# A change to a kernel

A Trainium2 kernel in raw Bass. Each change is traced through the code before it is run; then its result is given, and at the end why.

## The inputs

From the reference program:

~~~python
D_MODEL = 2048
BATCH = 1
SEQ = 256
DEPTH = 1
HEAD_DIM = 64
Q_BLOCK = 128
A_GROUPS = ((128, 1), (512, 4), (2048, 16))
A_HEADS_PER_GROUP = 4
A_HEADS = A_HEADS_PER_GROUP * len(A_GROUPS)
B_HEADS = 8
B_KV_HEADS = 2
B_WINDOW = 128
C_HEADS = 12
C_KV_HEADS = 2
CMP_BLOCK = 32
CMP_STRIDE = 16
CMP_HIDDEN = 256
SLC_BLOCK = 64
SLC_TOPK = 16
C_WINDOW = 512
N_BRANCHES = 3
D_FF = 5632
RMS_EPS = 1e-6
NEG_INF = -1e30
A_OUT = A_HEADS_PER_GROUP * HEAD_DIM
B_OUT = B_HEADS * HEAD_DIM
C_OUT = C_HEADS * HEAD_DIM
A_QKV_COLS = 3 * A_HEADS * HEAD_DIM
B_Q_COLS = B_HEADS * HEAD_DIM
B_KV_COLS = 2 * B_KV_HEADS * HEAD_DIM
C_Q_COLS = C_HEADS * HEAD_DIM
C_KV_COLS = 6 * C_KV_HEADS * HEAD_DIM
C_GATE_COLS = 3 * C_HEADS
GATE_COLS = N_BRANCHES * D_MODEL
IN_COLS = A_QKV_COLS + B_Q_COLS + B_KV_COLS + C_Q_COLS + C_KV_COLS + C_GATE_COLS + GATE_COLS
DEPTH_2 = 2
GRID_W = 64
D_MIX = D_MODEL
N_MIXERS = 4
D_GROUP = D_MIX // N_MIXERS
N_NA_HEADS = D_GROUP // HEAD_DIM
def setup_inputs(seed=0):
    out = dict(first_inputs(seed))
    for name, value in second_inputs(seed + 1).items():
        if name != "x":
            out[name + "_2"] = value
    return out
def setup_inputs(seed=0):
    import zlib
    import numpy as np
    out = dict(_drawn_inputs(seed))
    spreads = {}
    factors = {'qk_gain': 3.149,
     'sinks': 8.0,
     'cmp_pos': 8.0,
     'ffn2_norm': 2.83,
     'norm_g_2': 8.0,
     'b_ada_2': 7.006,
     'na_rel_bias_2': 8.0,
     'conv_b_2': 8.0,
     'conv_ln_g_2': 8.0,
     'conv_ln_b_2': 8.0,
     'final_g_2': 5.523}
    for name, (base, spread) in spreads.items():
        noise = np.random.default_rng([zlib.crc32(name.encode()), seed]).standard_normal(out[name].shape)
        drawn = base * np.exp(spread * noise) if base else spread * noise
        out[name] = __import__('jax').numpy.asarray(drawn.astype(out[name].dtype))
    for name, factor in factors.items():
        out[name] = (out[name] * factor).astype(out[name].dtype)
    return out
~~~

## The kernel

This version passes the check below. Parts that the changes do not touch are left out, as marked.

~~~python
from contextlib import ExitStack
from math import prod
import numpy as np
import concourse.bass as bass
from concourse import mybir
F32 = mybir.dt.float32
F32R = mybir.dt.float32r
ALU = mybir.AluOpType
ACT = mybir.ActivationFunctionType
AXX = mybir.AxisListType.X
P = 128
S = 256
TT = S // P
D = 2048
DC = D // P
FF = 5632
FC = FF // P
DH = 64
EPS = 1e-6
W2 = 2 * P
KC = 4
SLAB = KC * W2
RING = 4
SPLIT_FFN, SPLIT_MIX = 4, 3
WN, WK = 512, 2
# ... lines 26 to 32 stand in the diff
PROJ, GATES, BRANCH, OUTG = 18, 24, 24, D // WN
BR_SLABS = 4 + 8 + 16
MIX_SLABS = 4 * PROJ + 4 + 8 + 4 * GATES + BR_SLABS + 8 * OUTG
MIX_GROUPS = PROJ + 1 + GATES + BRANCH + OUTG
PIECE = 26
LAY_SLABS, LAY_GROUPS = 4 * PIECE + 4 + 8 * OUTG, PIECE + 4 + OUTG
S_F1, S_MIX = 0, FFN_SLABS
S_F2 = S_MIX + MIX_SLABS
S_LAY = [S_F2 + FFN_SLABS, S_F2 + FFN_SLABS + LAY_SLABS]
S_END = S_LAY[1] + LAY_SLABS
G_F1, G_MIX = 0, FFN_GROUPS
G_F2 = G_MIX + MIX_GROUPS
G_LAY = [G_F2 + FFN_GROUPS, G_F2 + FFN_GROUPS + LAY_GROUPS]
G_END = G_LAY[1] + LAY_GROUPS
X_READY = [G_F1, G_MIX, G_F2, G_LAY[0], G_LAY[1], G_END]
def bank_pairs():
    pairs = []
    for first, groups, ups in ((G_F1, FFN_GROUPS, GU_GROUPS), (G_MIX, MIX_GROUPS, 0), (G_F2, FFN_GROUPS, GU_GROUPS),
                               (G_LAY[0], LAY_GROUPS, 0), (G_LAY[1], LAY_GROUPS, 0)):
        start = 1 - pairs[-1] if pairs else 0
        pairs += [1 - start] * ups + [(start + i) % 2 for i in range(groups - ups)]
    return pairs
PAIR = bank_pairs()
ADA_GROUPS, ADA_LOADS = 12, 96
ADA_AT = [12 + m * 236 // ADA_LOADS for m in range(ADA_LOADS)]
NORMED = {0: (0, 2, 0), 1: (2, 2, 0), 2: (4, 2, 0), 3: (6, 2, 1), 4: (8, 2, 1), 5: (10, 2, 1),
          9: (12, 2, 2), 10: (14, 2, 2), 11: (16, 1, 3), 12: (17, 2, 4), 13: (19, 2, 4), 14: (21, 2, 4),
          16: (23, 1, 5), 17: (24, 1, 5)}
VALUES = {6: (0, 2), 7: (2, 2), 8: (4, 2), 11: (6, 1), 16: (7, 1), 17: (8, 1)}
CMP_GROUP = 15
A_COLS, B_Q, C_Q, C_KV = 2304, 2304, 3072, 3840
CGATE0, GATE0 = 4608, 4644
NEG = 1e33
def slopes(n):
    return [float(v) for v in np.float32(2.0) ** (np.float32(-8.0) * np.arange(1, n + 1, dtype=np.float32) / np.float32(n))]
SL_A, SL_B, SL_C = slopes(12), slopes(8), slopes(12)
CONST, _at = {}, 0
for _name, _w in (("ident", P), ("ones", P), ("blocks", P), ("eps", 1),
                  ("dist", 5 * S), ("cdist", 2 * NCMP), ("cmask", 2 * NCMP),
                  ("cos", S), ("sin", S), ("rot", P), ("dpos", 2 * S), ("dneg", 2 * S),
                  ("dft", 2 * P), ("dcos", 2 * S), ("dsin", 2 * S), ("wmask", DH)):
    CONST[_name] = (_at, _at + _w)
    _at += _w
CONST_COLS = _at
PIECES = (10, 11, 2, 3, 4, 6, 7, 8, 0, 1, 5, 9, 12)
OUT_ORDER = ((0, 0, 4), (1, 0, 4), (0, 4, 8), (1, 4, 8), (2, 0, 8), (3, 0, 8))
OUT_DONE = (12, 16, 24, 32)
GATE_AT = (5, 9, 21, 29)
BASE_END, MIX_END = CONST["eps"][1], CONST["cmask"][1]
def constant_table():
    c = np.zeros((P, CONST_COLS), np.float32)
    def put(name, value):
        a, b = CONST[name]
        c[:value.shape[0], a:b] = value
    p = np.arange(P)
    put("ident", np.eye(P))
    put("ones", np.ones((P, P)))
    put("blocks", (p[:, None] // DH == p[None, :] // DH).astype(float))
    put("eps", np.full((P, 1), EPS))
    t = np.arange(S)
    d = t[:, None] - t[None, :]
    def tiles(keep, dist=d):
        m = np.where(keep, dist, NEG)
        return m[P:, :]
    put("dist", np.concatenate([tiles((d >= 0) & (d <= 128)), tiles((d >= 0) & (d % 4 == 0)),
                                tiles((d >= 0) & (d % 16 == 0)), tiles((d >= 0) & (d <= 127)),
                                tiles(d >= 0)], axis=1))
    dc = t[:, None] - (CMP_STRIDE * np.arange(NCMP) + CMP_END)[None, :]
    put("cdist", np.concatenate([np.where(dc >= 0, dc, NEG)[:P], np.where(dc >= 0, dc, NEG)[P:]], 1))
    put("cmask", np.concatenate([(dc >= 0)[:P], (dc >= 0)[P:]], 1).astype(float))
    half = DH // 2
    inv = np.float32(10000.0) ** (-np.arange(half, dtype=np.float32) / np.float32(half))
    ang = (t.astype(np.float32)[:, None] * inv[None, :]).astype(np.float64)
    put("cos", np.cos(ang).T[p % half])
    put("sin", np.sin(ang).T[p % half])
    rot = np.zeros((P, P))
    for m in range(P):
        first = m % DH < half
        rot[m + half if first else m - half, m] = -1.0 if first else 1.0
# ... lines 112 to 120 left out
    put("dsin", np.concatenate([-n * np.sin(a)[:P], -n * np.sin(a)[P:]], 1))
    col = p % DH
    start = np.clip(col - 8, 0, DH - 16)
    kc = np.arange(DH)
    put("wmask", np.where((kc[None] >= start[:, None]) & (kc[None] < start[:, None] + 16), 0.0, -1e30))
    return c
PARAM_TILES = [
    [("ffn1_norm", 16), ("mix_norm", 16), ("ffn2_norm", 16), ("cmp_pos", 32), ("qk_gain", 6)],
    [("norm_g_2", 32), ("b_ada_2", 96)],
    [("conv_w_2a", 124)], [("conv_w_2b", 124)],
    [("conv_b_2", 8), ("conv_ln_g_2", 8), ("conv_ln_b_2", 8), ("c_2", 16)],
]
PCOL, _at = {}, 0
for _tile in PARAM_TILES:
    for _name, _w in _tile:
        PCOL[_name] = _at
        _at += _w
PARAMS = _at
SCR = 2 * SLAB
AT = 2 * SLAB
SILU = AT + 2 * FC * S
ADA_RING = SILU + 2 * WN
ADA_ACC = ADA_RING + 2 * SLAB
QK, VN = 0, 25 * S
GT = VN + TT * 9 * P
SQ, LN, RS, VRAW = GT, GT + 1024, GT + 2048, GT + 3072
CRAW, CBLK, CHID = GT + 4096, GT + 4608, GT + 5568
CTMP = CHID + 4 * 2 * NCMP
W2C = GT + 8192
OT = GT + 48 * S
T1 = 384
EW = T1 + 3 * S
EB = OT + 12 * S
PT = EB + 2 * EW
DIST = PT + 9 * P
LQ, LV = 0, 16 * S
FX = LV + 2 * TT * 4 * P
LG = FX + 4 * S
CT = LG + 16 * S
UPAD = CT + 8 * S
UW = S + TAPS - 1
CY = UPAD + 4 * UW
NB = CY + 4 * S
LSQ = NB + 48 * DH
LT1, LT2 = LSQ + 1024, LSQ + 2048
LEB = LT2 + 1024
LPT = LEB + 2048
TAP0, TAPN = 5, 8
GATED = NB
LATE_AT = SILU
UN = DIST + MIX_END - BASE_END
LNX = LPT
YRS = LPT + 512
LGT = 8192
MSP = GT + 16 * S
GATE_B, FINAL_B, DIAG, OTMP, RES = 0, 8192, CT, LG, CY
assert YRS + S <= LATE_AT and OTMP + 2 * WN <= FINAL_B and FINAL_B + D <= CT and DIAG + 2 * WN <= UPAD
assert RES + TT * D <= LSQ
assert LATE_AT + CONST_COLS - MIX_END <= UN and ADA_ACC + 2 * WN <= UN
class Signal:
    def __init__(self, handle, marks, final):
        self.handle, self.marks, self.final, self.n = handle, marks, final, 0
    def mark(self, *key):
        key = key[0] if len(key) == 1 else key
        self.n += 1
        self.marks[key] = self.n
        return self.handle, 1
    def after(self, *key):
        key = key[0] if len(key) == 1 else key
        return self.handle, self.marks[key] if self.final else 1
def build(nc, a, out, const, marks, final):
    ctx = ExitStack()
    with ctx:
        def sb(name, shape):
            return ctx.enter_context(nc.sbuf_tensor(name, shape, F32))
        def sbr(name, shape):
            return ctx.enter_context(nc.sbuf_tensor(name, shape, F32R))
        def sem(name):
            return ctx.enter_context(nc.semaphore(name))
# ... lines 200 to 205 stand in the diff
        par = sb("params", [P, PARAMS])
        mod = sb("mod", [P, 2, 48])
        ascale = sb("ascale", [P, 2, DC])
# ... lines 209 to 214 stand in the diff
        logit = sb("logit_b", [P, 4, 8])
        negmax = sb("negmax", [P, 2, 6])
        den = sb("den", [P, 2, 6])
        rden = sb("rden", [P, 2, 6])
        gn = sb("gn", [P, TT, 36])
# ... lines 220 to 226 stand in the diff
        ws = over("split_slabs", [P, SPLIT_FFN, 2, SLAB], F32R, 0)
        narrow_ws = over("narrow_split_slabs", [P, SPLIT_MIX, 2, SLAB], F32R, SHIFT)
        u_at = SHIFT + 3 * 2 * SLAB
        U = over("U", [P, UN], F32, u_at)
        ats = over("act_split", [P, 2, FC * S], F32R, u_at + AT)
        osp = over("heads_split", [P, 2, 12, S], F32R, u_at + QK)
        msp = over("merged_split", [P, 2, DC, S], F32R, u_at + MSP)
        ps = ctx.enter_context(nc.psum_tensor("ps", [P, 8, 512], F32))
        def u(start, *shape):
            v = U[0:shape[0], start:start + prod(shape[1:])]
            if len(shape) == 3:
                v = v.rearrange("p (a b) -> p a b", a=shape[1])
            if len(shape) == 4:
                v = v.rearrange("p (a b c) -> p a b c", a=shape[1], b=shape[2])
            return v
        def cst(name, rows=P):
            lo, hi = CONST[name]
            if hi <= BASE_END:
                return base[0:rows, lo:hi]
            at = DIST + lo - BASE_END if hi <= MIX_END else LATE_AT + lo - MIX_END
            return U[0:rows, at:at + hi - lo]
        def pcol(name, j=0, n=1):
            return par[:, PCOL[name] + j:PCOL[name] + j + n]
        ident, ones, blocks, eps = cst("ident"), cst("ones"), cst("blocks"), cst("eps")
        lnx = u(LNX, P, S)
        lgt, w2 = u(LGT, P, 3, 32), u(W2C, P, 2, 2, DH)
        y = u(SCR, P, TT, D)
        yrs = u(YRS, P, S)
        merged = u(GT, P, 48, S)
        qk, vn = u(QK, P, 25, S), u(VN, P, TT, 9, P)
        oT = u(OT, P, 12, S)
        ebufs = {"mix": u(EB, P, 2, EW), "na": u(LEB, P, 2, 1024), "ret": u(LEB, P, 2, 1024)}
        pts = {"mix": u(PT, P, 9 * P), "na": u(LPT, P, 4 * P)}
        lq, lv = u(LQ, P, 16, S), u(LV, P, 2 * TT, 4, P)
        lgate, cT, cy = u(LG, P, 16, S), u(CT, P, 8, S), u(CY, P, 4, S)
        upad, fx = u(UPAD, P, 4, UW), u(FX, P, 4, S)
        nbias = u(NB, P, 8, 6, DH)
        const_in, gain_in, par_in, mix_in, late_in, small_in, final_in, out_done, bias_in = (sem(n) for n in (
            "const_in", "gain_in", "par_in", "mix_in", "late_in", "small_in", "final_in", "out_done", "bias_in"))
        x_in = [sem(f"x_in{b}") for b in range(4)]
        slab_in = [sem(f"slab_in{k}") for k in range(RING)]
        ada_in = [sem(f"ada_in{k}") for k in range(2)]
        slab_done = sem("slab_done")
        evacuated = sem("evacuated")
        silu_done = sem("silu_done")
        hi_done, lo_pool, lo_vec = sem("hi_done"), sem("lo_pool"), sem("lo_vec")
        act_hi, act_lo = sem("act_hi"), sem("act_lo")
        act_turned = sem("act_turned")
        ada_step, ada_load, ada_red = sem("ada_step"), sem("ada_load"), sem("ada_red")
        h_ready, turned, squared, mean_done, root_done, rstd_ready, scaled, rounded = (signal(n) for n in (
            "h_ready", "x_turned", "squared", "mean_done", "root_done", "rstd_ready", "scaled", "rounded"))
        heads_ready, merged_ready = signal("heads_ready"), signal("merged_ready")
        pt_done = signal("params_transposed")
        pe_out = signal("small_products")
        pool_out = signal("masked_bias")
        act_out = signal("act_results")
        vec_out = signal("vector_results")
        part_done = signal("branch_part")
        scores, biased, expd, probs = (signal(n) for n in ("scores", "biased", "exponentials", "probs"))
        ptr, ptc, pv, o_out = (signal(n) for n in ("probs_transposed", "probs_copied", "values_summed", "heads_out"))
        slabs = []
        def rows(w, chunk0, n):
            return w.rearrange("(c p) n -> p c n", p=P)[:, chunk0:chunk0 + n, :]
        plain = set()
        def stage_view(n, chunks, cols):
            return stage[:, n % RING, 0:chunks * cols].rearrange("p (c w) -> p c w", c=chunks)
        def quarters(w, col, split=True):
            for k in range(DC // KC):
                n = len(slabs)
                slabs.append([(stage_view(n, KC, W2), rows(w, k * KC, KC)[:, :, col:col + W2])])
                if not split:
                    plain.add(n)
        def paired_heads(w, col, per, j0):
            for k in range(DC // KC):
                n = len(slabs)
                view = stage_view(n, KC, W2)
                src = rows(w, k * KC, KC)[:, :, col:col + 2 * per * DH].rearrange("p c (g j d) -> p c g j d", g=2, j=per)
                slabs.append([(view[:, :, (2 * j + g) * DH:(2 * j + g + 1) * DH], src[:, :, g, j0 + j, :])
# ... lines 305 to 317 left out
        def stream():
# ... lines 319 to 335 left out
            for w, per, kc_ in ((a["w_branch_b"][0], 4, 4), (a["w_branch_c"][0], 6, 3)):
                src = w.rearrange("(g j d) n -> g d j n", g=2, j=per)
                for k in range(D // W2):
# ... lines 339 to 345 left out
            for l in range(2):
# ... lines 347 to 349 left out
                for w in (a["w_fft_2"][l], a["conv_w_pw_2"][l]):
                    for k in range(2):
                        n = len(slabs)
                        slabs.append([(stage_view(n, KC, W2), rows(w, 0, KC)[:, :, k * W2:(k + 1) * W2])])
                        plain.add(n)
# ... lines 355 to 365 left out
        nth, nth_pool, nth_vec, slot, before, _user, _k = {}, {}, {}, {}, {}, {}, 0
# ... lines 367 to 393 left out
        def slab_part(n, which, width=SLAB):
# ... lines 395 to 404 left out
        def turn_bank(r, b, half):
            return ps[:, (6 if r == 2 or b % 2 == 0 else 4) + half, :].rearrange("p (c s) -> p c s", c=2)
# ... lines 407 to 411 left out
        def segment(T, bank, col, ecol, n, q, k, half, **more):
            return dict(T=T, bank=bank, col=col, ecol=ecol, n=n, q=q, k=k, half=half, **more)
        def block_of(T, col, n, val):
            return dict(T=T, col=col, n=n, v=val)
        def finish(units, name):
            for i, un in enumerate(units):
# ... lines 418 to 421 left out
                for T in range(TT):
                    mine = [b for b in un["blocks"] if b["T"] == T]
                    for b in mine:
                        b["first"], b["last"] = b is mine[0], b is mine[-1]
            return units
        def units_mix():
            units = []
            for hh in range(4):
                half, c = hh % 2, [(4 * g + hh) // 2 for g in range(3)]
                vcols = slice(half * DH, half * DH + DH)
                segs = [segment(0, 4, g * P, g * P, P, qk[:, c[g], :], qk[:, 6 + c[g], :], half, dist=dist_of(g, 0), slope=SL_A[4 * g + hh])
                        for g in range(3)]
                segs += [segment(1, 5 + g // 2, (g % 2) * S, T1 + g * S, S, qk[:, c[g], :], qk[:, 6 + c[g], :], half, dist=dist_of(g, 1),
# ... lines 435 to 437 left out
                units.append(dict(segs=segs, blocks=blks, half=half, out=oT[:, hh // 2, :],
                                  softmax=[dict(col=0, n=384), dict(col=T1, n=768)]))
            for hh in range(8):
# ... lines 441 to 445 left out
                units.append(dict(segs=segs, blocks=blks, half=g, out=oT[:, 2 + j, :], sink=hh,
                                  softmax=[dict(col=0, n=P + 1), dict(col=T1, n=S + 1)]))
            for hh in range(12):
# ... lines 449 to 462 left out
                units.append(dict(segs=segs, blocks=blks + cmps, half=g, out=oT[:, 6 + j, :], gate=hh, softmax=soft))
            return finish(units, ("mix",))
        def units_na(l):
            units = []
            for hh in range(8):
                half, c = hh % 2, hh // 2
                vcols = slice(half * DH, half * DH + DH)
                segs = [segment(T, 4 + T, 0, 512 * T, S, lq[:, c, :], lq[:, 4 + c, :], half,
                                nbias=nbias[:, hh, 2 - 2 * T:6 - 2 * T, :].rearrange("p a b -> p (a b)")) for T in range(TT)]
                blks = [block_of(T, 512 * T + kb * P, P, lv[:, kb, c, vcols]) for T in range(TT) for kb in range(TT)]
                units.append(dict(segs=segs, blocks=blks, half=half, out=cT[:, c, :],
                                  softmax=[dict(col=0, n=S), dict(col=512, n=S)]))
            return finish(units, ("na", l))
        def units_ret(l):
            units = []
            for hh in range(8):
                half, c = hh % 2, hh // 2
                vcols = slice(half * DH, half * DH + DH)
                segs = [segment(st, 4 + st, 0, st * S, S, lq[:, 12 + c, :], lq[:, 8 + c, :], half) for st in range(TT)]
                units.append(dict(segs=segs, blocks=[], half=half, head=hh, out=cT[:, 4 + c, :],
# ... lines 483 to 510 left out
        def _(sp):
# ... lines 512 to 548 left out
            for l in range(2):
                for n in range(S_LAY[l], S_LAY[l] + LAY_SLABS):
                    load(n)
                    k = n - S_LAY[l] - 6
                    if k == 0:
                        sp.wait_ge(*(h_ready.after("cat", 0, 2) if l else rstd_ready.after(3)))
# ... lines 555 to 558 left out
            sp.dma_start(u(FINAL_B, P, D), a["final_g_2"].unsqueeze(0).partition_broadcast(P)).then_inc(final_in, 16)
            for T in range(TT):
                for k in range(2):
                    cols = slice(k * (D // 2), (k + 1) * (D // 2))
                    sp.wait_ge(*vec_out.after("res", 2 * T + k))
                    sp.dma_start(out[0, T * P:(T + 1) * P, cols], u(RES, P, TT, D)[:, T, cols]).then_inc(out_done, 16)
            sp.wait_ge(out_done, 64)
        @block.gpsimd
        def _(pool):
# ... lines 568 to 571 left out
            for n in range(S_END):
# ... lines 573 to 585 left out
                for l in range(2):
                    if n == S_LAY[l] + 4:
# ... lines 588 to 590 left out
                        for k in range(4):
                            rows_ = u(NB, P, 48, DH)[:, 12 * k:12 * k + 12, :]
                            nc.gpsimd.tensor_tensor(rows_, rows_, mask, ALU.add).then_inc(*pool_out.mark(l, k))
        @block.tensor
        def _(pe):
# ... lines 596 to 599 left out
            def split_passes(bank, n, moving, first, last, chunks=KC, width=W2, col0=0, outs=2):
                w = [slab_part(n, i, chunks * width).rearrange("p (c w) -> p c w", c=chunks) for i in range(2)]
                pe.wait_ge(hi_done, nth[n])
                for c in range(outs):
                    for kk in range(chunks):
                        for i in range(2):
                            at = col0 + c * P
                            mm(bank[:, c * S:(c + 1) * S], w[0][:, kk, at:at + P], moving(kk, i),
                               start=first and c == 0 and kk == 0 and i == 0, stop=False)
# ... lines 609 to 627 left out
            def wide_passes(pair, n, stationary, first, last):
                w = [slab_part(n, i).rearrange("p (c w) -> p c w", c=WK) for i in range(2)]
                pe.wait_ge(hi_done, nth[n])
                for kk in range(WK):
                    for T in range(TT):
                        for i in range(2):
                            mm(ps[:, 2 * pair + T, :], stationary(kk, i)[:, T * P:(T + 1) * P], w[0][:, kk, :],
                               start=first and kk == 0 and i == 0, stop=False)
# ... lines 636 to 782 left out
            def scores_of(un):
# ... lines 784 to 786 left out
                for seg in segs:
                    rows_ = slice(seg["half"] * DH, seg["half"] * DH + DH)
# ... lines 789 to 800 left out
            def values_of(un):
                pe.wait_ge(*ptc.after(un["key"]))
                for i, b in sorted(enumerate(un["blocks"]), key=lambda ib: ib[1]["T"]):
                    last = mm(ps[un["half"] * DH:(un["half"] + 1) * DH, 3, b["T"] * P:(b["T"] + 1) * P],
                              b["v"], un["pT"][0:b["n"], i * P:(i + 1) * P], start=b["first"], stop=b["last"])
                last.then_inc(*pv.mark(un["key"]))
            def decayed_values(un):
                pe.wait_ge(*biased.after(un["key"]))
                pe.wait_ge(*o_out.after(un["before"]))
                r0, hh = un["half"] * DH, un["head"]
# ... lines 811 to 814 left out
            first = units_mix()
# ... lines 816 to 819 left out
            for step in range(len(first) + 1):
                if step < len(first):
                    scores_of(first[step])
                if step < GATES:
                    product(gg + 1 + step, sA + 4 * step, midway=first[step - 1] if step else None)
                else:
                    transposes_of(first[-1])
                if 0 < step < len(first):
                    values_of(first[step - 1])
            g, n = gg + 1 + GATES, sA + 4 * GATES
            pe.wait_ge(*heads_ready.after(0))
            for _k in range(4):
                for half in range(2):
                    pe.wait_ge(evacuated, g - 1)
                    last = split_passes(acc(g), n, chunks_of(osp, 0, 2), True, True, chunks=2, width=512, col0=half * W2)
                    last.then_inc(*((slab_done, 1) if half == 1 else part_done.mark(g)))
                    g += 1
                n += 1
            values_of(first[-1])
# ... lines 839 to 968 left out
        def _(act):
            fn = nc.scalar.activation
            def chained(ins, *key):
                ins.then_inc(*act_out.mark(*key))
                act.wait_ge(*act_out.after(*key))
# ... lines 974 to 1000 left out
            def rstd_of(r):
                act.wait_ge(*mean_done.after(r))
                fn(root[:, r % 2, :], meansq[:, r % 2, :], ACT.Sqrt, bias=eps, scale=1.0 / D).then_inc(*root_done.mark(r))
# ... lines 1004 to 1014 left out
            def silu(f, j, s0, r):
                act.wait_ge(slab_done, s0 + 16 * j + 8)
                act.wait_ge(*rstd_ready.after(r))
                if f + j > 0:
                    act.wait_ge(act_turned, GU_GROUPS * f + j)
                for T in range(TT):
                    last = fn(u(SILU, P, TT, WN)[:, T, :], ps[:, 2 * gate_acc(f) + T, :], ACT.Silu, scale=rstd[:, r, T:T + 1])
# ... lines 1022 to 1065 left out
            for p in range(PROJ + 1):
# ... lines 1067 to 1076 left out
                if q in NORMED:
# ... lines 1078 to 1080 left out
                    chained(fn(u(LN + (q % 2) * 512, P, n * S), ps[:, 5, 0:n * S], ACT.Ln, bias=eps, scale=1.0 / DH), "pln", q)
# ... lines 1082 to 1103 left out
            chained(fn(kcs[:, 1, :], ps[:, 5, 0:NCMP], ACT.Ln, bias=eps, scale=1.0 / DH), "kcln")
# ... lines 1105 to 1126 left out
            first = units_mix()
            act.wait_ge(*vec_out.after("qk", PROJ - 1))
            act.wait_ge(*vec_out.after("kc"))
            for step in range(len(first) + 1):
                n = sA + 4 * step
                round_upto(n + 2)
                if step == len(first):
                    for k in range(5):
                        if k == 0:
                            act.wait_ge(*scores.after(first[-1]["key"]))
                            act.wait_ge(*o_out.after(first[-3]["key"]))
                        fn(osp[:, 0, 2 * k:2 * k + 2, :], oT[:, 2 * k:2 * k + 2, :], ACT.Copy).then_inc(*rounded.mark("heads", k))
                if step > 0:
                    p = step - 1
                    act.wait_ge(slab_done, n)
                    fn(merged[:, 2 * p:2 * p + 2, :], acc(gg + 1 + p), ACT.Exp, scale=-1.0).then_inc(*act_out.mark("gexp", p))
                if step < len(first):
                    round_upto(n + 3)
                    exps(first[step])
                    round_upto(n + 4)
                if step > 0:
                    pt_copies(first[step - 1])
            n = sA + 4 * GATES
            round_upto(n + 6)
            act.wait_ge(*o_out.after(first[-1]["key"]))
# ... lines 1152 to 1164 left out
            for l in range(2):
# ... lines 1166 to 1171 left out
                na, ret = units_na(l), units_ret(l)
                for p in range(PIECE + 1):
                    round_upto(s0 + min(4 * p + 2, 4 * PIECE))
                    q = p - 1
                    if q in (2, 3) or q >= 18:
                        act.wait_ge(slab_done, s0 + 4 * q + 4)
                        if q - 1 == 2 or q - 1 >= 18:
                            act.wait_ge(evacuated, g0 + q)
                        fn(u(LT2, P, 512), acc(g0 + q), ACT.Tanh, scale=0.5).then_inc(*act_out.mark("lexp", l, q))
                    round_upto(s0 + min(4 * p + 3, 4 * PIECE))
                    if 10 <= p < 18:
                        exps(na[p - 10])
                    if q in (9, 10) or q in (15, 16):
                        v = q - 1
                        which, c0 = (0 if v < 10 else 1), 2 * (v % 2)
                        act.wait_ge(*pe_out.after("lvt", l, v))
                        for c in range(2):
                            last = fn(lv[:, 2 * which:2 * which + 2, c0 + c, :],
                                      ps[:, 7, c * S:(c + 1) * S].rearrange("p (t c) -> p t c", t=TT), ACT.Copy)
                        last.then_inc(*act_out.mark("lv", l, v))
                    if 10 < p <= 18:
                        round_upto(s0 + 4 * p + 4)
                        pt_copies(na[p - 11])
                    if 18 <= p < 26:
                        hh = p - 18
                        act.wait_ge(*vec_out.after("dexp", l, hh))
                        fn(ebufs["ret"][:, hh % 2, 512:1024], ebufs["ret"][:, hh % 2, 512:1024], ACT.Exp).then_inc(*act_out.mark("dec", l, hh))
                    if 20 <= p < 24:
                        act.wait_ge(*pe_out.after("fy", l, p - 20))
                        fn(fx[:, p - 20, :], ps[:, 7, 0:S], ACT.Copy).then_inc(*act_out.mark("fy", l, p - 20))
                    if p == 22:
                        act.wait_ge(*vec_out.after("centred", l))
                        fn(u(LSQ, P, 1024), u(CY, P, 1024), ACT.Square).then_inc(*act_out.mark("ysq", l))
                    if p == 23:
                        act.wait_ge(*pe_out.after("var", l))
                        chained(fn(lnx, ps[:, 1, 0:S], ACT.Ln, bias=eps, scale=1.0 / 512), "yln", l)
                        fn(yrs, lnx, ACT.Exp, scale=-0.5).then_inc(*act_out.mark("yrs", l))
                    if p == 24:
                        act.wait_ge(*vec_out.after("yaff", l))
                        fn(u(CY, P, 1024), u(CY, P, 1024), ACT.Silu).then_inc(*act_out.mark("csilu", l))
                act.wait_ge(slab_done, s0 + 4 * PIECE)
                act.wait_ge(*vec_out.after("gated", l, 0))
                def cat_hi(c):
                    fn(hx[:, 0, 4 + 2 * c:6 + 2 * c, :], cT[:, 2 * c:2 * c + 2, :], ACT.Copy).then_inc(*rounded.mark("cat", l, c))
                cat_hi(0)
                cat_hi(1)
                act.wait_ge(*o_out.after("ret", l, 7))
                for c in range(2):
                    fn(u(LSQ + 512 * c, P, 512), u(CT + (4 + 2 * c) * S, P, 512), ACT.Square).then_inc(*act_out.mark("rsq", l, c))
                for c in range(2):
                    act.wait_ge(*pe_out.after("rstat", l, c))
                    fn(u(LT1 + 512 * c, P, 512), ps[:, 6 + c, :], ACT.Ln, bias=eps, scale=1.0 / DH).then_inc(*act_out.mark("rln", l, c))
                for c in range(2):
                    act.wait_ge(*act_out.after("rln", l, c))
                    fn(u(LT1 + 512 * c, P, 512), u(LT1 + 512 * c, P, 512), ACT.Exp, scale=-0.5).then_inc(*act_out.mark("rrs", l, c))
                round_upto(s0 + 4 * PIECE + 4)
                for c in range(2):
                    act.wait_ge(*vec_out.after("gated", l, 1 + c))
                    cat_hi(2 + c)
                n = s0 + 4 * PIECE + 4
                for i in range(8 * OUTG):
                    round_upto(n + min(i + 4, 8 * OUTG - 1))
                    for p in range(OUTG):
                        if i == GATE_AT[p]:
                            act.wait_ge(*pe_out.after("gate_b", l, p))
                            fn(u(GATE_B, P, D)[:, p * WN:(p + 1) * WN], ps[:, 6 + p % 2, :], ACT.Copy).then_inc(*act_out.mark("gate_b", l, p))
                        if p < 3 and i == OUT_DONE[p] + 2:
                            squares(4 + l, p)
                round_upto(s0 + LAY_SLABS - 1)
            squares(5, 3)
            rstd_of(5)
        @block.vector
        def _(dve):
            v = nc.vector
            def chained(ins, *key):
                ins.then_inc(*vec_out.mark(*key))
                dve.wait_ge(*vec_out.after(*key))
            def mean(r):
# ... lines 1250 to 1257 stand in the diff
                    m = 4 * b + 2 * half
                    if shift is not None:
                        t = u(LSQ + 512 * half, P, 2, S)
                        if b > 0 and half == 0:
                            dve.wait_ge(*h_ready.after(r, b - 1))
                        for c in range(2):
                            last = v.tensor_scalar(t[:, c, :], turn_bank(r, b, half)[:, c, :], gain[:, m + c:m + c + 1],
                                                   shift[:, m + c:m + c + 1], ALU.mult, ALU.add)
                        chained(last, "shifted", r, b, half)
                        last = v.tensor_tensor(hx[:, 1, m:m + 2, :], t, hx[:, 0, m:m + 2, :].bitcast(F32), ALU.subtract)
                    else:
                        for c in range(2):
                            last = v.scalar_tensor_tensor(hx[:, 1, m + c, :], turn_bank(r, b, half)[:, c, :], gain[:, m + c:m + c + 1],
                                                          hx[:, 0, m + c, :].bitcast(F32), ALU.mult, ALU.subtract)
                last.then_inc(*h_ready.mark(r, b))
            def norm_vec(r, gain, shift=None):
                mean(r)
                rstd_of(r)
                dve.wait_ge(*rstd_ready.after(r))
                for b in range(5):
                    if b < 4:
                        for T in range(TT):
                            cols = slice(b * WN, (b + 1) * WN)
                            last = v.tensor_scalar(y[:, T, cols], x[:, T, cols], rstd[:, r, T:T + 1], None, ALU.mult)
                        last.then_inc(*scaled.mark(r, b))
                    if b > 0:
                        rest_h(r, b - 1, gain, shift)
            def slab_lo(n):
                if n in by_vector:
                    dve.wait_ge(hi_done, nth[n])
                    v.tensor_tensor(slab_part(n, 1), stage[:, n % RING, :], slab_part(n, 0).bitcast(F32), ALU.subtract).then_inc(lo_vec, 1)
            def ada(f, m):
                b, k = m // 8, m % 8
                dve.wait_ge(ada_in[m % 2], 16 * ((ADA_LOADS * f + m) // 2 + 1))
                if k == 0 and ADA_GROUPS * f + b >= 2:
                    dve.wait_ge(ada_red, ADA_GROUPS * f + b - 1)
                w, total = u(ADA_RING, P, 2, WK, WN)[:, m % 2], u(ADA_ACC, P, 2, WN)[:, b % 2, :]
                if k == 0:
                    ins = v.tensor_scalar(total, w[:, 0, :], cact[:, 0:1], None, ALU.mult)
                else:
                    dve.wait_ge(ada_load, ADA_LOADS * f + m)
                    ins = v.scalar_tensor_tensor(total, w[:, 0, :], cact[:, 2 * k:2 * k + 1], total, ALU.mult, ALU.add)
                ins.then_inc(ada_step, 1)
                dve.wait_ge(ada_step, ADA_LOADS * f + m + 1)
                v.scalar_tensor_tensor(total, w[:, 1, :], cact[:, 2 * k + 1:2 * k + 2], total, ALU.mult, ALU.add).then_inc(ada_load, 1)
            def late_params():
                mean(0)
                dve.wait_ge(*pt_done.after(len(PARAM_TILES) - 1))
                for t in range(1, len(PARAM_TILES)):
                    chained(params(t), "par", t)
                for q in (0, 2, 4):
                    last = v.tensor_scalar(pcol("qk_gain", q), pcol("qk_gain", q), DH ** -0.5, None, ALU.mult)
                last.then_inc(*vec_out.mark("gains"))
            def ffn_vec(f, s0, g0, r):
                def gated(j):
                    at = GU_GROUPS * f + j
                    dve.wait_ge(slab_done, s0 + 16 * j + 16)
                    dve.wait_ge(silu_done, at + 1)
                    sil = u(SILU, P, TT, WN)
                    for T in range(TT):
                        last = v.scalar_tensor_tensor(sil[:, T, :], acc2(g0)[:, T, :], rstd[:, r, T:T + 1], sil[:, T, :], ALU.mult, ALU.mult)
                    last.then_inc(evacuated, 1)
                def rest_act(j):
                    at = GU_GROUPS * f + j
                    for k in range(2):
                        part = slice((4 * j + 2 * k) * S, (4 * j + 2 * k + 2) * S)
                        dve.wait_ge(act_hi, 2 * at + k + 1)
                        last = v.tensor_tensor(ats[:, 1, part], ps[:, 6 + k, :], ats[:, 0, part].bitcast(F32), ALU.subtract)
                    last.then_inc(act_lo, 1)
                def between(i):
                    slab_lo(s0 + i)
                    for m in range(ADA_LOADS):
                        if ADA_AT[m] == i:
                            ada(f, m)
                def residual(d):
                    dve.wait_ge(slab_done, s0 + GU_SLABS + DOWN * (d + 1))
                    xs = x[:, :, d * WN:(d + 1) * WN]
                    v.scalar_tensor_tensor(xs, acc2(g0 + GU_GROUPS + d), 0.5, xs, ALU.mult, ALU.add).then_inc(evacuated, 1)
# ... lines 1336 to 1358 left out
            def modulation(f):
                dve.wait_ge(ada_red, ADA_GROUPS * (f + 1))
                chained(v.tensor_tensor(mod[:, f, :], ps[:, 4, 0:48], pcol("b_ada_2", 48 * f, 48), ALU.add), "mod", f)
                chained(v.scalar_tensor_tensor(ascale[:, f, :], mod[:, f, 16:32], 1.0, pcol("norm_g_2", 16 * f, 16), ALU.add, ALU.mult),
# ... lines 1363 to 1368 left out
            def log_sigmoid():
                dve.wait_ge(*act_out.after("lexp"))
                yv, zv, wv = lgt[:, 1, :], lgt[:, 0, :], lgt[:, 2, :]
                chained(v.tensor_scalar(zv, yv, 2.0, None, ALU.add), "l0")
                chained(v.reciprocal(zv, zv), "l1")
                chained(v.tensor_tensor(zv, zv, yv, ALU.mult), "l2")
                chained(v.tensor_tensor(yv, zv, zv, ALU.mult), "l3")
                chained(v.tensor_scalar(wv, yv, 1.0 / 19, 1.0 / 17, ALU.mult, ALU.add), "l4")
                for k in range(15, 0, -2):
                    chained(v.tensor_tensor(wv, wv, yv, ALU.mult), "l5", k)
                    chained(v.tensor_scalar(wv, wv, 1.0 / k, None, ALU.add), "l6", k)
                chained(v.tensor_tensor(wv, wv, zv, ALU.mult), "l7")
                flat = logit[:, :, :].rearrange("p a b -> p (a b)")
                chained(v.tensor_scalar(flat, flat, 0.0, None, ALU.min), "l8")
                chained(v.scalar_tensor_tensor(flat, wv, -2.0, flat, ALU.mult, ALU.add), "l9")
            chained(params(0), "par", 0)
# ... lines 1385 to 1389 left out
            for p in range(PROJ + 1):
# ... lines 1391 to 1416 left out
                if p == CMP_GROUP + 1:
# ... lines 1418 to 1426 left out
                    chained(last, "craw")
                    for kv in range(2):
                        dst = u(CBLK + kv * 480, P, DC, 30)
                        pos = pcol("cmp_pos", 16 * kv, 16).unsqueeze(2).broadcast_to([P, DC, 30])
                        last = v.tensor_tensor(dst, dst, pos, ALU.add)
# ... lines 1432 to 1435 left out
            ins = v.tensor_scalar(ct, ct, 1.0, None, ALU.add)
            ins.then_inc(evacuated, 1)
            dve.wait_ge(evacuated, gg + 1)
            v.reciprocal(ct, ct).then_inc(*vec_out.mark("cgate"))
# ... lines 1440 to 1442 left out
            def bias_of(un):
# ... lines 1444 to 1450 left out
                for seg in un["segs"]:
                    sc = ps[:, seg["bank"], seg["col"]:seg["col"] + seg["n"]]
                    dst = un["E"][:, e, seg["ecol"]:seg["ecol"] + seg["n"]]
                    if seg.get("nbias") is not None:
                        last = v.tensor_tensor(dst, sc, seg["nbias"], ALU.add)
                    else:
                        last = v.scalar_tensor_tensor(dst, seg["dist"], -seg["slope"], sc, ALU.mult, ALU.add)
                chained(last, "bias", un["key"])
# ... lines 1459 to 1461 left out
            def normalise(un):
                e, k = un["e"], len(un["softmax"])
                dve.wait_ge(*expd.after(un["key"]))
                for i, sm in enumerate(un["softmax"]):
                    if sm.get("mask") is not None:
                        cols = un["E"][:, e, sm["col"]:sm["col"] + sm["n"]]
                        chained(v.tensor_tensor(cols, cols, sm["mask"], ALU.mult), "msk", un["key"], i)
                        chained(v.reduce_sum(den[:, e, i:i + 1], cols, AXX), "msum", un["key"], i)
                if un.get("gate") is not None:
                    chained(v.tensor_scalar(den[:, e, 0:k], den[:, e, 0:k], 1e-30, None, ALU.max), "dmax", un["key"])
                chained(v.reciprocal(rden[:, e, 0:k], den[:, e, 0:k]), "rden", un["key"])
                if un.get("gate") is not None:
                    gcols = gn[:, :, 3 * un["gate"]:3 * un["gate"] + 3]
                    rv = rden[:, e, 0:6].rearrange("p (t b) -> p t b", t=TT)
                    chained(v.tensor_tensor(rv, rv, gcols, ALU.mult), "rgate", un["key"])
# ... lines 1477 to 1480 left out
            def head_out(un):
                dve.wait_ge(*pv.after(un["key"]))
                r0 = un["half"] * DH
                v.tensor_copy(un["out"][r0:r0 + DH, :], ps[r0:r0 + DH, 3, 0:S]).then_inc(*o_out.mark(un["key"]))
            first = units_mix()
# ... lines 1486 to 1491 left out
            for step in range(len(first) + 1):
                if step < len(first):
                    bias_of(first[step])
                if step > 1:
                    head_out(first[step - 2])
                if step == len(first):
                    for k in range(5):
                        heads_rest(k)
                if step > 0:
                    p = step - 1
                    dve.wait_ge(*act_out.after("gexp", p))
                    G = merged[:, 2 * p:2 * p + 2, :]
                    v.tensor_scalar(G, G, 1.0, None, ALU.add).then_inc(evacuated, 1)
                    dve.wait_ge(evacuated, gg + 1 + p + 1)
                    v.reciprocal(G, G).then_inc(*vec_out.mark("gate", p))
                if step < len(first):
                    normalise(first[step])
            g, n = gg + 1 + GATES, sg + 12 + 4 * GATES
            dve.wait_ge(*vec_out.after("gate", GATES - 1))
            def merge(br, pair, g):
# ... lines 1512 to 1515 left out
                else:
                    chained(v.tensor_tensor(G, G, product_, ALU.mult), "gp", g)
                    M = merged[:, 2 * pair:2 * pair + 2, :]
                    v.tensor_tensor(M, M, G, ALU.add).then_inc(evacuated, 1)
# ... lines 1520 to 1528 left out
            head_out(first[-1])
# ... lines 1530 to 1543 left out
            for p in range(OUTG + 1):
# ... lines 1545 to 1547 left out
                if p > 0:
                    dve.wait_ge(slab_done, n + 8 * p)
                    X = x[:, :, (p - 1) * WN:p * WN]
                    v.tensor_tensor(X, X, acc2(g + p - 1), ALU.add).then_inc(evacuated, 1)
# ... lines 1552 to 1562 left out
            for l in range(2):
# ... lines 1564 to 1567 left out
                def taps(first_tap, last_tap):
                    for at in range(first_tap, min(last_tap, 4 * TAPS)):
# ... lines 1570 to 1572 left out
                        if k == 0:
                            ins = v.tensor_scalar(cy[:, c, :], src, col, pcol("conv_b_2", 4 * l + c), ALU.mult, ALU.add)
                        else:
                            dve.wait_ge(*vec_out.after("tap", l, c, k - 1))
                            ins = v.scalar_tensor_tensor(cy[:, c, :], src, col, cy[:, c, :], ALU.mult, ALU.add)
# ... lines 1578 to 1584 left out
                def evacuate(q):
# ... lines 1586 to 1592 left out
                    elif q in (2, 3):
# ... lines 1594 to 1596 left out
                        ins = v.scalar_tensor_tensor(mid, u(LT2, P, 2, S), 1.0, mid, ALU.add, ALU.mult)
# ... lines 1598 to 1609 left out
                    else:
                        dve.wait_ge(*act_out.after("lexp", l, q))
                        ins = v.scalar_tensor_tensor(lgate[:, 2 * (q - 18):2 * (q - 18) + 2, :], u(LT2, P, 2, S), 1.0, k2, ALU.add, ALU.mult)
                    ins.then_inc(evacuated, 1)
                def decay(hh):
# ... lines 1615 to 1618 left out
                    chained(v.tensor_scalar(neg, cst("dneg"), logit[:, 2 + l, hh:hh + 1], None, ALU.mult), "dn", l, hh)
                    v.scalar_tensor_tensor(tab, cst("dpos"), logit[:, l, hh:hh + 1], neg, ALU.mult, ALU.add
                                           ).then_inc(*vec_out.mark("dexp", l, hh))
                def rotate(q):
# ... lines 1623 to 1628 left out
                    chained(v.tensor_tensor(t, ps[:, 6, :].rearrange("p (c s) -> p c s", c=2), sinb, ALU.mult), "rotp", l, q)
                    chained(v.tensor_tensor(pair, pair, cosb, ALU.mult), "rotc", l, q)
                    v.tensor_tensor(pair, pair, t, ALU.add).then_inc(*vec_out.mark("rotq", l, q))
                for p in range(PIECE + 1):
# ... lines 1633 to 1643 left out
                    if p == 22:
                        dve.wait_ge(*pe_out.after("mean", l))
                        mu = u(LT2 + 512, P, S)
                        chained(v.tensor_scalar(mu, ps[:, 1, 0:S], 1.0 / 512, None, ALU.mult), "mu", l)
# ... lines 1648 to 1682 left out
                    if p == 23:
# ... lines 1684 to 1687 left out
                        chained(last, "yg", l)
                        for c in range(4):
                            last = v.tensor_scalar(cy[:, c, :], cy[:, c, :], pcol("conv_ln_b_2", 4 * l + c), None, ALU.add)
# ... lines 1691 to 1698 left out
                def gated_product(k):
# ... lines 1700 to 1705 left out
                    chained(v.tensor_copy(hx[:, 0, o, :], gated), "ghi", l, k)
# ... lines 1707 to 1711 left out
                for c in range(2):
                    dve.wait_ge(*act_out.after("rrs", l, c))
                    o = cT[:, 4 + 2 * c:6 + 2 * c, :]
                    chained(v.tensor_tensor(o, o, u(LT1 + 512 * c, P, 2, S), ALU.mult), "rn", l, c)
# ... lines 1716 to 1728 left out
                def residual(p):
# ... lines 1730 to 1733 left out
                    gate = u(GATE_B, P, 1, D)[:, :, cols].broadcast_to([P, TT, WN])
                    chained(v.tensor_tensor(t, acc2(g + p), gate, ALU.mult), "ogate", l, p)
                    v.tensor_tensor(x[:, :, cols], x[:, :, cols], t, ALU.add).then_inc(evacuated, 1)
# ... lines 1737 to 1748 left out
            dve.wait_ge(*rstd_ready.after(5))
            dve.wait_ge(final_in, 16)
            for T in range(TT):
                for k in range(2):
                    cols = slice(k * (D // 2), (k + 1) * (D // 2))
                    v.scalar_tensor_tensor(u(RES, P, TT, D)[:, T, cols], x[:, T, cols], rstd[:, 5, T:T + 1], u(FINAL_B, P, D)[:, cols],
# ... lines 1755 to 1759 left out
def program(nc, shapes, marks, final):
    a = {n: nc.dram_tensor(f"in_{n}", shapes[n], F32, kind="ExternalInput").ap() for n in NAMES}
    const = nc.dram_tensor("in_constants", (P, CONST_COLS), F32, kind="ExternalInput").ap()
    out = nc.dram_tensor("out", (1, S, D), F32, kind="ExternalOutput").ap()
# ... lines 1764 to 1776 left out
~~~

## The check

Each version is built for the chip and then run in the instruction-level simulator with its race detector on. The run must end, and the outputs must be finite and agree with the reference within bounds. A version can fail by a data race, a semaphore race, a deadlock, NaN or inf, wrong values, a read of memory that it has not written, or a refusal by the build. The simulator fills memory that was never written with NaN and refuses most reads of bytes that still belong to an earlier tile.

## Change 1, to the kernel above

~~~diff
--- before.py
+++ after.py
@@ -26,7 +26,7 @@
 DOWN = FC // WK
 NCMP, CMP_STRIDE, CMP_END = 15, 16, 31
 TAPS = 31
-ARENA_PAD, SHIFT = 32, 16
+SHIFT = 16
 GU_GROUPS, DOWN_GROUPS = FF // WN, D // WN
 GU_SLABS = 16 * GU_GROUPS
 FFN_SLABS, FFN_GROUPS = GU_SLABS + DOWN * DOWN_GROUPS, GU_GROUPS + DOWN_GROUPS
@@ -200,6 +200,7 @@
         def signal(name):
             return Signal(sem(name), marks.setdefault(name, {}), final)
         x = sb("x_res", [P, TT, D])
+        hx_at = nc.sbuf_base
         hx = sbr("h_split", [P, 2, DC, S])
         stage = sb("stage", [P, RING, SLAB])
         base = sb("base_consts", [P, BASE_END])
@@ -209,6 +210,7 @@
         ssq = sb("ssq", [P, 2, TT, 4])
         meansq = sb("meansq", [P, 2, TT])
         root = sb("root", [P, 2, TT])
+        newton = sb("newton", [P, 3, TT])
         rstd = sb("rstd", [P, 6, TT])
         cact = sb("cact", [P, DC])
         sinks = sb("sinks_b", [P, 8])
@@ -220,7 +222,8 @@
         kc = sb("kc", [P, NCMP])
         vc = sb("vc", [P, 2, DH])
         kcs = sb("kcs", [P, 3, NCMP])
-        arena = sb("arena", [P, ARENA_PAD + SHIFT + 3 * 2 * SLAB + UN])
+        arena_pad = (-(-hx_at // 32) * 32 - -(-nc.sbuf_base // 32) * 32) % 256 // 4
+        arena = sb("arena", [P, arena_pad + SHIFT + 3 * 2 * SLAB + UN])
         arena_at = nc.sbuf_base - (SHIFT + 3 * 2 * SLAB + UN) * 4
         def over(name, shape, dtype, at):
             return nc.alloc_sbuf_tensor_at(name, shape, dtype, offset=arena_at + 4 * at)
@@ -1250,8 +1253,14 @@
                 dve.wait_ge(*squared.after(8 * r + 7))
                 v.reduce_sum(meansq[:, r % 2, :], ssq[:, r % 2, :, :], AXX).then_inc(*mean_done.mark(r))
             def rstd_of(r):
+                first, step, half = newton[:, 0, :], newton[:, 1, :], newton[:, 2, :]
+                dve.wait_ge(*mean_done.after(r))
+                chained(v.tensor_scalar(half, meansq[:, r % 2, :], -0.5 / D, -0.5 * EPS, ALU.mult, ALU.add), "half", r)
                 dve.wait_ge(*root_done.after(r))
-                v.reciprocal(rstd[:, r, :], root[:, r % 2, :]).then_inc(*rstd_ready.mark(r))
+                chained(v.reciprocal(first, root[:, r % 2, :]), "inverse", r)
+                chained(v.tensor_tensor(step, first, first, ALU.mult), "square", r)
+                chained(v.tensor_tensor(step, step, half, ALU.mult), "step", r)
+                v.scalar_tensor_tensor(rstd[:, r, :], step, 1.5, first, ALU.add, ALU.mult).then_inc(*rstd_ready.mark(r))
             def rest_h(r, b, gain, shift=None):
                 for half in range(2):
                     dve.wait_ge(*rounded.after(r, b, half))
~~~

### Trace

1. The hunks in the diff's order.
 - Constants: `ARENA_PAD` (32 floats) goes, `SHIFT = 16` stays.
 - Allocation: `hx_at = nc.sbuf_base` is taken between `x_res` and `h_split`.
 - Allocation: new SBUF tensor `newton`, [P, 3, TT] F32, between `root` and `rstd`.
 - Arena: a computed `arena_pad` replaces the 32; `arena_at` is still counted back from the end.
 - Vector `rstd_of(r)`: a wait on `mean_done`, four chained operations on `vec_out` (keys "half", "inverse", "square", "step"), and a final `scalar_tensor_tensor` that writes `rstd[:, r, :]` and marks `rstd_ready`. No PSUM bank is touched.

2. Does removing the name leave a use behind? The one printed use was in `arena = sb("arena", ...)`, and that line is rewritten. The other printed offsets use `SHIFT`, `SLAB` and `UN`. Closed for the printed lines.

3. Pad expression. `-(-hx_at // 32) * 32` rounds up to 32, and so does the second term; the difference is taken `% 256` and then `// 4`. Python's remainder is never negative, so the pad is 0, 8, ..., 56 floats. With tensors starting on 32-byte boundaries: x_res takes 16384 bytes, so `h_split` starts at 16384 (relative to the first tensor). Then h_split 32768 and stage 16384 reach 65536. After that: base 385*4=1540 to 1568, params 502*4=2008 to 2016, mod 384, ascale 128, giving 69632. ssq 64, meansq 32, root 32, newton 24 to 32, rstd 64, cact 64, sinks 32, giving 69952. logit 128, negmax 64, den 64, rden 64, gn 288, kc 64, vc 512, kcs 192, giving 71328. The pad is (16384 - 71328) mod 256 = 96 bytes, that is 24 floats.

4. Where do the overlays land? After: 71328 + 96 = 71424. Before: the arena began at 71296 and its pad was 128 bytes, so also 71424. On this accounting `arena_at` does not move at all. The residue 71424 - 16384 = 55040 = 215*256 also shows what the formula aims at: the split slabs and `h_split` agree modulo 256. If the allocator also rounds the end of the arena, that rounding is the same in both versions.

5. Do the overlays stay inside the arena? The size after the pad is SHIFT 16 + 6*1024 + UN. UN = DIST + 1340, with GT = 6400 + 2304 = 8704, OT = 20992, EB = 24064, PT = 26368, DIST = 27520, so UN = 28860. The sum is 35020 floats = 140080 bytes. `arena_at` is the end minus exactly that, so a pad of zero or more keeps it at or after the arena's start. `U` ends at the arena's end. `ws` runs from 0 over 8*1024 floats, reaching 2*SLAB - 16 floats into U, below SCR = 2*SLAB, as before.

6. Space. The end is 71424 + 140080 = 211504 bytes, against about 208 KiB = 212992 usable per the Trainium skill on SBUF. The total equals the old one: newton's 32 bytes come out of the pad. Room remains.

7. Arithmetic. ScalarE computes `root` = sqrt(meansq/D + EPS). `half` = meansq*(-0.5/D) + (-0.5*EPS) = -a/2, where a is the same argument. `first` = 1/root, `step` = first², then step*half = -a*first²/2. The last line is (step + 1.5)*first = first*(1.5 - a*first²/2). That is Newton's step for 1/sqrt(a), with the right sign and order. For a = 4 and first = 0.5 it gives 0.5*(1.5 - 0.5) = 0.5. A relative error e in `first` becomes about -1.5e², so results get closer, and an input near the root cannot blow up. The values are finite, since EPS keeps a above 0.

8. Shapes and operands. `newton[:, i, :]`, `meansq[:, r % 2, :]`, `root[:, r % 2, :]` and `rstd[:, r, :]` are all [P, 2] F32 in SBUF with two immediates at most. All start at partition 0, so two-input operations start in one quadrant, and the VectorE hang condition of the Trainium skill's Vector engine page does not arise.

9. Read after write on VectorE. The DRAIN does not make such a read safe, so each pair needs a semaphore. reduce_sum to "half": `dve.wait_ge(*mean_done.after(r))`. "half" is chained. root: `root_done.after(r)`. "inverse", "square" and "step" are each `chained`, which increments `vec_out` and waits for that count. The final operation reads `step` and `first`, both waited for. Its result is read in `norm_vec` after `dve.wait_ge(*rstd_ready.after(r))`, and on ScalarE's `silu` after the same signal. Each slice of `newton` is written before its first read in every call.

10. In-place write: `v.tensor_tensor(step, step, half, ...)` has output and input with the same access pattern, element for element, a shape of use that reads each element before writing it. The earlier writer is waited for. Closed.

11. Reuse for the next r. For r = 1, "half" overwrites a slice whose last reader was "step" of r = 0, which was waited for. `first` is overwritten by "inverse" for r = 1, while its last reader is the final operation of r = 0, marked in `rstd_ready`. `norm_vec` waits on it for its own r only, and for r = 1 the chained "half" lies between on the in-order queue. `meansq` slot r % 2 is rewritten by mean(r + 2); its VectorE reader "half" is chained, and ScalarE's reader is covered by `root_done`, which `rstd_of(r)` waits for.

12. Can the new wait deadlock? `mean_done` for r is incremented by VectorE's own `mean(r)`. ScalarE's root waits for the same mark, and the old code already waited for `root_done`, so the mean already had to precede `rstd_of`. For r = 0 it comes from `late_params`; for others `norm_vec` calls `mean(r)` first, or, for r = 2 and 5, the vector block calls it directly before `rstd_of(r)`. No cycle is added.

13. `vec_out` counts rise by four per call. Waiters use `marks[key]` from the recorded first build, so later values shift together. Only VectorE marks this signal, in program order. Do keys collide? The printed keys ("shifted", "par", "bias", "rden", "mu", "l0"...) do not match the four new ones; keys on omitted lines are not visible. The locals `first`, `step` and `half` live inside `rstd_of` and do not disturb the outer `first = units_mix()` or the `step` loops.

14. Weighing. No fault was met. The riskiest new access is VectorE's read of `meansq` for "half", closed by the wait on `mean_done.after(r)`; the next is the arena's computed pad, which lands `arena_at` on the same byte as before. The forecast is a pass, with small doubt over omitted lines.

Verdict before the run: it passes the check (chance of passing: 94 in 100).

### Result

The version passed the check. It also gave the right result on a Trainium2 chip.

## Why change 1 passed

A near version failed with a data race:

~~~text
RaceCondition: Single-core race (core 0)
READ(meansq) without proper synchronization with prior op WRITE(meansq) which is DVE instruction #427, but this READ is only synchronized with DVE instructions through #426.
Prior Instruction I-30487 : DVE TensorReduce wait:S[squared]>=16 out=[dt.float32@meansq_set+2:[[4, 128], [1, 2]]] in=[dt.float32@ssq_set+8:[[16, 128], [4, 2], [1, 4]]] op=AluOpType.add axis=AxisListType.X  update:S[mean_done]++1
[cut]
~~~

From that version to this one:

~~~diff
--- before.py
+++ after.py
@@ -27,5 +27,5 @@
 NCMP, CMP_STRIDE, CMP_END = 15, 16, 31
 TAPS = 31
-ARENA_PAD, SHIFT = 32, 16
+SHIFT = 16
 GU_GROUPS, DOWN_GROUPS = FF // WN, D // WN
 GU_SLABS = 16 * GU_GROUPS
@@ -201,4 +201,5 @@
             return Signal(sem(name), marks.setdefault(name, {}), final)
         x = sb("x_res", [P, TT, D])
+        hx_at = nc.sbuf_base
         hx = sbr("h_split", [P, 2, DC, S])
         stage = sb("stage", [P, RING, SLAB])
@@ -222,5 +223,6 @@
         vc = sb("vc", [P, 2, DH])
         kcs = sb("kcs", [P, 3, NCMP])
-        arena = sb("arena", [P, ARENA_PAD + SHIFT + 3 * 2 * SLAB + UN])
+        arena_pad = (-(-hx_at // 32) * 32 - -(-nc.sbuf_base // 32) * 32) % 256 // 4
+        arena = sb("arena", [P, arena_pad + SHIFT + 3 * 2 * SLAB + UN])
         arena_at = nc.sbuf_base - (SHIFT + 3 * 2 * SLAB + UN) * 4
         def over(name, shape, dtype, at):
@@ -1253,4 +1255,5 @@
             def rstd_of(r):
                 first, step, half = newton[:, 0, :], newton[:, 1, :], newton[:, 2, :]
+                dve.wait_ge(*mean_done.after(r))
                 chained(v.tensor_scalar(half, meansq[:, r % 2, :], -0.5 / D, -0.5 * EPS, ALU.mult, ALU.add), "half", r)
                 dve.wait_ge(*root_done.after(r))
~~~

The easiest place to break was the new read of `meansq` by the "half" `tensor_scalar`. In `norm_vec`, `mean(r)` issues the `reduce_sum` and `rstd_of(r)` follows at once on the same engine. The VectorE page says the DRAIN does not make a same-engine read-after-write safe without a semaphore. `dve.wait_ge(*mean_done.after(r))` supplies the wait. The existing `root_done` wait stands after "half", too late for it.

The near version lacked just that line in `rstd_of`. Its message names the TensorReduce writing `meansq_set+2` under `squared>=16`; 8r+8 = 16 gives r = 1, and element offset 2 is slot 1. The write is DVE #427, while the read was synchronized only through #426. The reader's line is cut. The only other printed read of `meansq`, ScalarE's Sqrt, follows a wait on `mean_done`, so the reader is the "half" operation. For r = 0, `late_params` runs chained operations after `mean(0)`, which likely covered that case. In the kernel before the change, the printed `rstd_of` did not read `meansq` on VectorE, so no wait was needed.

The other four operations are ordered by `chained` and `root_done`, and readers of `rstd` by `rstd_ready`.

The near version also had the fixed pad. Its message says nothing of the arena, and no run of the arena change without the wait is shown.

The trace in hindsight. The forecast was right. Step 9 decided it: "reduce_sum to "half": `dve.wait_ge(*mean_done.after(r))`", with the rule that each such pair needs a semaphore. The recount agrees: 71328 + 96 = 71424, 35020 * 4 = 140080, end 211504 against about 208 KiB.

Among the places that rest on left-out lines are step 12's "for others `norm_vec` calls `mean(r)` first" and step 13's absence of key collisions. The pass and the right result on the chip show that none of these doubts caused a failure in this build.

To carry over. When a change adds a VectorE read of a value that an earlier VectorE instruction writes and that so far only another engine read, check that a wait that covers the write (such as one on the writer's semaphore) or an explicit drain stands before the new read. A wait placed after it does not help, and queue order is not enough.
